# A change to a kernel

A Trainium2 kernel in Tile for eight cores. Each change is traced through the code before it is run; then its result is given, and at the end why.

## The inputs

From the reference program:

~~~python
D_MODEL = 1024
BATCH = 1
SEQ = 1024
DEPTH = 1
CHUNK = 64
N_META = 16
ATTN_HEADS = 8
ATTN_HEAD_DIM = 64
ATTN_WIDTH = ATTN_HEADS * ATTN_HEAD_DIM
Q_BLOCK = 128
SSM_WIDTH = 512
SSM_GROUP = 16
SSM_GROUPS = SSM_WIDTH // SSM_GROUP
SSM_STATE = 64
D_FF = 2816
CONV_WIDTH = 3
RMS_EPS = 1e-6
SPLITS = (ATTN_WIDTH, 2 * ATTN_WIDTH, 3 * ATTN_WIDTH, 3 * ATTN_WIDTH + ATTN_HEADS,
          3 * ATTN_WIDTH + ATTN_HEADS + SSM_WIDTH)
IN_WIDTH = 3 * ATTN_WIDTH + ATTN_HEADS + SSM_WIDTH + 2 * D_MODEL
kernel_name = "hybrid_fox_s5_convffn_meta"
_drawn_inputs = setup_float32
def setup_float32(seed: int = 0) -> dict:
    key = jax.random.key(0)
    ks = jax.random.split(key, 24)
    f32 = jnp.float32
    n = lambda k, shape, s: jax.random.normal(k, shape, f32) * s
    L = DEPTH
    log_dt = jax.random.uniform(ks[13], (L, SSM_GROUPS), f32, math.log(1e-3), math.log(1e-1))
    lam_im = jnp.broadcast_to(math.pi * jnp.arange(SSM_STATE, dtype=f32), (L, SSM_GROUPS, SSM_STATE))
    return {
        "x": jax.random.normal(ks[0], (BATCH, SEQ, D_MODEL), f32),
        "meta_tokens": n(ks[1], (N_META, D_MODEL), 1.0),
        "norm_mix_g": 1.0 + n(ks[2], (L, D_MODEL), 0.02),
        "w_in": n(ks[3], (L, D_MODEL, IN_WIDTH), D_MODEL ** -0.5),
        "b_forget": 2.0 + n(ks[4], (L, ATTN_HEADS), 0.5),
        "w_attn_out": n(ks[5], (L, ATTN_WIDTH, D_MODEL), ATTN_WIDTH ** -0.5),
        "ssm_lambda_re": -0.5 + n(ks[6], (L, SSM_GROUPS, SSM_STATE), 0.01),
        "ssm_lambda_im": lam_im + n(ks[7], (L, SSM_GROUPS, SSM_STATE), 0.01),
        "ssm_b_re": n(ks[8], (L, SSM_GROUPS, SSM_STATE, SSM_GROUP), (2 * SSM_GROUP) ** -0.5),
        "ssm_b_im": n(ks[9], (L, SSM_GROUPS, SSM_STATE, SSM_GROUP), (2 * SSM_GROUP) ** -0.5),
        "ssm_c_re": n(ks[10], (L, SSM_GROUPS, SSM_GROUP, SSM_STATE), SSM_STATE ** -0.5),
        "ssm_c_im": n(ks[11], (L, SSM_GROUPS, SSM_GROUP, SSM_STATE), SSM_STATE ** -0.5),
        "ssm_d": n(ks[12], (L, SSM_WIDTH), 1.0),
        "ssm_log_dt": log_dt,
        "w_glu": n(ks[14], (L, SSM_WIDTH, 2 * D_MODEL), SSM_WIDTH ** -0.5),
        "w_o": n(ks[15], (L, D_MODEL, D_MODEL), D_MODEL ** -0.5),
        "norm_ffn_g": 1.0 + n(ks[16], (L, D_MODEL), 0.02),
        "w_ffn_up": n(ks[17], (L, D_MODEL, 2 * D_FF), D_MODEL ** -0.5),
        "ffn_conv_w": n(ks[18], (L, CONV_WIDTH, 2 * D_FF), CONV_WIDTH ** -0.5),
        "ffn_conv_b": n(ks[19], (L, 2 * D_FF), 0.01),
        "w_ffn_down": n(ks[20], (L, D_FF, D_MODEL), D_FF ** -0.5),
        "norm_final_g": 1.0 + n(ks[21], (D_MODEL,), 0.02),
    }
def setup_float32(seed=0):
    import zlib
    import numpy as np
    out = dict(_drawn_inputs(seed))
    spreads = {}
    factors = {'norm_mix_g': 6.29,
     'ssm_lambda_re': 8.0,
     'ssm_lambda_im': 2.953,
     'ssm_b_re': 4.144,
     'ssm_b_im': 4.179,
     'ssm_c_re': 4.199,
     'ssm_c_im': 4.172,
     'ssm_log_dt': 3.037,
     'norm_ffn_g': 4.012,
     'ffn_conv_b': 8.0,
     'norm_final_g': 2.747}
    for name, (base, spread) in spreads.items():
        noise = np.random.default_rng([zlib.crc32(name.encode()), seed]).standard_normal(out[name].shape)
        drawn = base * np.exp(spread * noise) if base else spread * noise
        out[name] = __import__('jax').numpy.asarray(drawn.astype(out[name].dtype))
    for name, factor in factors.items():
        out[name] = (out[name] * factor).astype(out[name].dtype)
    return out
def setup_inputs():
    return {k: jnp.asarray(v).astype(jnp.bfloat16) for k, v in setup_float32(0).items()}
~~~

## The kernel

This version passes the check below. Parts that the changes do not touch are left out, as marked.

~~~python
import math
from concourse import bass, mybir
from concourse.masks import make_identity
BF = mybir.dt.bfloat16
F32 = mybir.dt.float32
ACT = mybir.ActivationFunctionType
ALU = mybir.AluOpType
AX = mybir.AxisListType
D = 1024
L = 1040
NM = 16
# ... lines 12 to 18 stand in the diff
TILES = [(128 * i, min(128, L - 128 * i)) for i in range(9)]
CH = [(0, 512), (512, 512), (1024, 16)]
R3 = [(0, 3), (3, 3), (6, 2)]
DEP = mybir.DependencyInfo(mybir.DependencyClass.Sync, mybir.DependencyReason.DATA)
def _ins(i):
    return getattr(i, 'ins', i)
def input_shard_spec():
    return {}
def kernel(tc, ins, outs):
    nc = tc.nc
    V, S, G, T, SY = nc.vector, nc.scalar, nc.gpsimd, nc.tensor, nc.sync
    pid = nc.partition_id()
    out = outs[0]
    from contextlib import ExitStack
    es = ExitStack()
    with es:
        sb = es.enter_context(tc.tile_pool(name="sb", bufs=1))
        cur = [sb]
        def tl(shape, dt, name, pool=None, **kw):
            return (pool or cur[0]).tile(shape, dt, name=name, **kw)
        kw = dict(allow_slow_non_contiguous=True)
        gx = tl([128, 2, 8, 130], BF, "gx")
        az = tl([128, 8, 130], BF, "az")
        xnT = tl([128, KT, L], BF, "xnT")
        og = xnT[:].rearrange("p a b -> p (a b)")[:, 0 : 8 * D].rearrange("p (a d) -> p a d", a=8)
        def ovl(ap2, lo, n):
            a = ap2[:, lo : lo + n]
            return bass.AP(a.tensor, a.offset, [list(a.ap[0]), [128, 8], [1, n]])
        def a2a(dst, src, sem, acq):
            inc = cc.remote_dma_broadcast_einops(dst, src, remote_sem=sem, rearrange="R p S f -> S p R f")
            cc.wait_inc(sem, inc, acquire=[acq])
        ident = tl([128, 128], BF, "ident")
        make_identity(nc, ident[:])
        ones_f = tl([128, 128], F32, "ones_f")
        V.memset(ones_f[:], 1.0)
        ones_b = tl([128, 128], BF, "ones_b")
        V.memset(ones_b[:], 1.0)
        tri = tl([128, 128], F32, "tri")
        G.affine_select(out=tri[:], in_=ones_f[:], pattern=[[1, 128]], compare_op=ALU.is_ge, fill=0.0, base=0, channel_multiplier=-1)
# ... lines 58 to 60 left out
        G.affine_select(out=msk[:], in_=zer[:], pattern=[[-1, 128]], compare_op=ALU.is_ge, fill=NEG, base=0, channel_multiplier=1)
        epsb = tl([128, 1], F32, "epsb")
        V.memset(epsb[:], EPS)
        idx = tl([128, 147], F32, "idx")
# ... lines 65 to 69 left out
        gmr = tl([8, 2, 128], BF, "gmr")
        S.dma_start(out=gmr[:, 0], in_=ins["norm_mix_g"].rearrange("o (k p) -> (o k) p", p=128))
        w_in = ins["w_in"][0].rearrange("(k p) n -> p k n", p=128)
        wall = tl([128, KT, 514], BF, "wall")
        V.memset(wall[:, :, 193:194], 0.0)
        SY.dma_start_transpose(out=xnT[:, :, 16:144], in_=x[0:128, :])
        SY.dma_start_transpose(out=xnT[:, :, 0:16], in_=meta[:, :])
        SY.dma_start_transpose(out=xnT[:, :, 144:272], in_=x[128:256, :])
        for lo, hi in ((256, 512), (512, 768), (768, 1024)):
            SY.dma_start_transpose(out=xnT[:, :, 16 + lo : 16 + hi], in_=x[lo:hi, :])
        for dst, base in ((0, 0), (64, 512), (128, 1024), (194, 1544)):
            S.dma_start(out=wall[:, :, dst : dst + 64], in_=w_in[:, :, bass.ds(pid * 64 + base, 64)])
        S.dma_start(out=wall[:, :, 192:193], in_=w_in[:, :, bass.ds(pid + 1536, 1)], **kw)
        lre = tl([128, 2], BF, "lre")
        lim = tl([128, 2], BF, "lim")
        ldt = tl([128, 2], BF, "ldt")
        bre = tl([128, 2, 16], BF, "bre")
        bim = tl([128, 2, 16], BF, "bim")
        cre = tl([32, 2, 64], BF, "cre")
        cim = tl([32, 2, 64], BF, "cim")
        g4 = bass.ds(pid * 4, 4)
        for h in range(2):
            src = ins["ssm_log_dt"][:, g4].rearrange("o (p g) -> o g p", g=2)[:, h, :]
            G.dma_start(out=ldt[64 * h : 64 * h + 64, :], in_=src.to_broadcast([64, 2]), **kw)
        G.dma_start(out=lre[:], in_=ins["ssm_lambda_re"][0, g4, :].rearrange("(p g) n -> (g n) p", g=2), **kw)
        G.dma_start(out=lim[:], in_=ins["ssm_lambda_im"][0, g4, :].rearrange("(p g) n -> (g n) p", g=2), **kw)
        G.dma_start(out=bre[:], in_=ins["ssm_b_re"][0, g4].rearrange("(p g) n c -> (g n) p c", g=2), **kw)
        G.dma_start(out=bim[:], in_=ins["ssm_b_im"][0, g4].rearrange("(p g) n c -> (g n) p c", g=2), **kw)
# ... lines 98 to 108 stand in the diff
                in_=w_in[:, :, bass.ds(pid * 128 + 2056 + 1024 * j, 128)],
            )
        wat = tl([128, 4, D], BF, "wat")
        wgl = tl([128, 4, 2 * D], BF, "wgl")
        wo = tl([128, 8, D], BF, "wo")
        for h in range(2):
            SY.dma_start(out=wgl[:, 2 * h : 2 * h + 2], in_=ins["w_glu"][0, 256 * h : 256 * h + 256].rearrange("(k p) n -> p k n", p=128))
        SY.dma_start(out=wat[:], in_=ins["w_attn_out"][0].rearrange("(k p) n -> p k n", p=128))
        cvr = tl([44, 4, 128], BF, "cvr")
        SY.dma_start(out=cvr[:, 0:3], in_=ins["ffn_conv_w"][0].rearrange("j (f p) -> f j p", p=128))
        SY.dma_start(out=cvr[:, 3], in_=ins["ffn_conv_b"][0].rearrange("(f p) -> f p", p=128))
        SY.dma_start(out=gmr[:, 1], in_=ins["norm_ffn_g"].rearrange("o (k p) -> (o k) p", p=128))
        gl = tl([128, D], BF, "gl")
        SY.dma_start(out=gl[:], in_=ins["norm_final_g"].rearrange("(o d) -> o d", o=1).to_broadcast([128, D]), **kw)
        for h in range(2):
            SY.dma_start(out=wo[:, 4 * h : 4 * h + 4], in_=ins["w_o"][0, 512 * h : 512 * h + 512].rearrange("(k p) n -> p k n", p=128))
# ... lines 125 to 128 left out
        def fetch(o, i):
# ... lines 130 to 132 left out
            sent.append(d)
        for g in range(NF // 2):
            rv = rg.tile([128, KT, 256], BF, name="rg")
            fetch(rv[:], w_up[:, :, 256 * g : 256 * g + 256])
            rt = rg.tile([128, KT, 256], BF, name="rg")
            fetch(rt[:], w_up[:, :, 2816 + 256 * g : 3072 + 256 * g])
            rw = rg.tile([128, 2, D], BF, name="rg")
            fetch(rw[:], ins["w_ffn_down"][0, 256 * g : 256 * g + 256, :].rearrange("(t p) n -> p t n", p=128))
            ring.append((rv, rt, rw))
        psA = tc.tile_pool(name="psA", bufs=2, space=bass.MemoryType.PSUM)
        ps = psA.__enter__()
        def two():
            return ps.tile([128, 2, 512], F32, name="two")
        def one(dt=F32, w=512):
            return ps.tile([128, w], dt, name="one")
        def other(dt=F32, w=512):
# ... lines 149 to 334 stand in the diff
                        pu[32 * j : 32 * j + 32, p, 0:260],
                        lhsT=wall[:, k, 194 + 32 * p : 226 + 32 * p],
                        rhs=xnT[:, k, j::4],
                        start=(k == 0),
# ... lines 339 to 353 stand in the diff
            for h in range(2):
# ... lines 355 to 371 stand in the diff
            G.tensor_tensor(tt1[:, :, 0:m, :], A, pa.unsqueeze(3).to_broadcast([128, 2, m, 32]), ALU.mult)
            G.tensor_tensor(tt2[:, :, 0:m, :], B, pb.unsqueeze(3).to_broadcast([128, 2, m, 32]), ALU.mult)
# ... lines 374 to 472 stand in the diff
            qs = slice(p0, w)
# ... lines 474 to 512 stand in the diff
        fp = es.enter_context(tc.tile_pool(name="fp", bufs=3, reuse_waits="tile"))
        psB = es.enter_context(tc.tile_pool(name="psB", bufs=6, space=bass.MemoryType.PSUM, reuse_waits="tile"))
        def one(dt=F32, w=512):
            return psB.tile([128, w], dt, name="o")
        cvf = tl([128, 4, 44], F32, "cvf")
        gff = tl([128, KT], F32, "gff")
        pt = one(BF, 1024)
        for j in range(4):
            T.transpose(pt[:, 44 * j : 44 * j + 44], cvr[:, j], ident[0:44, 0:44])
        T.transpose(pt[:, 176:184], gmr[:, 1], ident[0:8, 0:8])
        V.tensor_copy(cvf[:], pt[:, 0:176].rearrange("a (j f) -> a j f", j=4))
        V.tensor_copy(gff[:], pt[:, 176:184])
        aa2 = tl([128, 4, 130], BF, "aa2")
        zz2 = tl([128, 4, 130], BF, "zz2")
        for h in range(2):
            V.tensor_copy(zz2[64 * h : 64 * h + 64], az[64:128, h::2, :])
# ... lines 529 to 531 left out
        for m in range(8):
            pb = one()
            for half in range(2):
                for r in range(4):
                    c0 = D * half + 128 * m
# ... lines 537 to 550 left out
        sq = tl([128, 8, 130], BF, "sq2")
# ... lines 552 to 557 left out
        pn = one()
# ... lines 559 to 570 left out
        py = psB.tile([128, 2, 512], F32, name="py", bufs=1)
# ... lines 572 to 613 left out
        fo = tl([128, D], BF, "fo")
        for c in range(2):
            V.scalar_tensor_tensor(fo[:, 512 * c : 512 * c + 512], py[:, c, :], fr[:], gl[:, 512 * c : 512 * c + 512], ALU.mult, ALU.mult)
        inc = cc.remote_dma_broadcast_einops(og, fo[:], remote_sem=sems[3], repeat="R p f -> S p R f")
        cc.wait_inc(sems[3], inc, acquire=[xnT[:]])
        SY.dma_start(out=out[0].rearrange("(r p) d -> p r d", p=128), in_=og)
~~~

## The check

Each version is built for the chip and then run in the instruction-level simulator with its race detector on. The run must end, and the outputs must be finite and agree with the reference within bounds. A version can fail by a data race, a semaphore race, a deadlock, NaN or inf, wrong values, a read of memory that it has not written, or a refusal by the build. The simulator fills memory that was never written with NaN and refuses most reads of bytes that still belong to an earlier tile. Tile gives a tile its slot at its first write; tiles of one tag take their slots in the order in which the code first writes them, while other ready work may be reordered; a deadlock over slots is found when the kernel is built.

## Change 1, to the kernel above

~~~diff
--- before.py
+++ after.py
@@ -12,7 +12,7 @@
 KT = 8
 CH4 = [(0, 272), (272, 256), (528, 256), (784, 256)]
 NF = 22
-NRING = 15
+NRING = 12
 EPS = 1e-6
 MAGIC = 12582912.0
 NEG = -1e30
@@ -98,11 +98,11 @@
         for t, nm in ((cre, "ssm_c_re"), (cim, "ssm_c_im")):
             for p in range(2):
                 src = ins[nm][0, bass.ds(pid * 4 + 2 * p, 2)].rearrange("g c n -> c g n")
-                G.dma_start(out=t[16 * p : 16 * p + 16], in_=src, **kw)
+                SY.dma_start(out=t[16 * p : 16 * p + 16], in_=src, **kw)
         bfg = tl([128, 1], BF, "bfg")
-        G.dma_start(out=bfg[:], in_=ins["b_forget"][:, bass.ds(pid, 1)].to_broadcast([128, 1]), **kw)
+        SY.dma_start(out=bfg[:], in_=ins["b_forget"][:, bass.ds(pid, 1)].to_broadcast([128, 1]), **kw)
         dc1 = tl([32, 2], BF, "dc1")
-        G.dma_start(out=dc1[:], in_=ins["ssm_d"][0, bass.ds(pid * 64, 64)].rearrange("(p h) -> h p", p=2), **kw)
+        SY.dma_start(out=dc1[:], in_=ins["ssm_d"][0, bass.ds(pid * 64, 64)].rearrange("(p h) -> h p", p=2), **kw)
         for j in range(2):
             SY.dma_start(
                 out=wall[:, :, 258 + 128 * j : 386 + 128 * j],
@@ -149,186 +149,207 @@
             return ps.tile([128, w], dt, name="other")
         tm_cm = tc.tile_pool(name="tm", bufs=1)
         tm = tm_cm.__enter__()
-        xp_cm = tc.tile_pool(name="xp", bufs=1)
-        xp = xp_cm.__enter__()
         cur[0] = tm
+        ms = tc.manual_schedule()
+        ms.__enter__()
+        def flat(t):
+            return t[:].rearrange("a b c -> a (b c)")
+        def bc(col, n):
+            return col.unsqueeze(2).to_broadcast([col.shape[0], 2, n])
         NI = 147
-        lr = tl([128, 2], F32, "lr")
-        li = tl([128, 2], F32, "li")
-        V.tensor_copy(lr[:], lre[:])
-        V.tensor_copy(li[:], lim[:])
-        dt = tl([128, 2], F32, "dt")
-        S.activation(dt[:], ldt[:], ACT.Exp)
-        aa = tl([128, 2], F32, "aa")
-        V.tensor_tensor(aa[:], lr[:], dt[:], ALU.mult)
+        f2 = [128, 2]
+        gmf = tl([128, KT], F32, "gmf")
+        gm8 = tl([128, KT], F32, "gm8")
+        lr, li, dt, aa, th, thn, u1, qa, qb, den, qre, qim = (
+            tl(f2, F32, n) for n in "lr li dt aa th thn u1 qa qb den qre qim".split()
+        )
         mag = tl([128, 2, NI], F32, "mag")
-        for p in range(2):
-            S.activation(mag[:, p, :], idx[:], ACT.Exp, scale=aa[:, p : p + 1])
-        th = tl([128, 2], F32, "th")
-        thn = tl([128, 2], F32, "thn")
-        V.scalar_tensor_tensor(th[:], li[:], 1.0 / (2.0 * math.pi), dt[:], ALU.mult, ALU.mult)
-        V.tensor_scalar(thn[:], th[:], MAGIC, MAGIC, ALU.add, ALU.subtract)
-        V.tensor_tensor(th[:], th[:], thn[:], ALU.subtract)
-        ang = tl([128, 2, 2, NI], F32, "ang", xp)
-        angn = tl([128, 2, 2, NI], F32, "angn", xp)
-        for p in range(2):
-            for q in range(2):
-                V.tensor_scalar(ang[:, q, p, :], idx[:], th[:, p : p + 1], 0.25 * q, ALU.mult, ALU.add)
-        V.tensor_scalar(angn[:], ang[:], MAGIC, MAGIC, ALU.add, ALU.subtract)
-        V.tensor_tensor(ang[:], ang[:], angn[:], ALU.subtract)
+        ang = tl([128, 2, 2, NI], F32, "ang")
+        angn = tl([128, 2, 2, NI], F32, "angn")
         sn = tl([128, 2, 2, NI], F32, "sn")
-        S.activation(sn[:], ang[:], ACT.Sin, scale=6.283185)
         sink = sn[:, 0, :, 9:139]
         cosk = sn[:, 1, :, 9:139]
         pw = tl([128, 2, 2, 17], F32, "pw")
         npw = tl([128, 2, 2, 17], F32, "npw")
-        for q in range(2):
-            G.tensor_tensor(pw[:, q, :, 0:9], mag[:, :, 0:9], sn[:, q, :, 0:9], ALU.mult)
-            G.tensor_tensor(pw[:, q, :, 9:17], mag[:, :, 139:147], sn[:, q, :, 139:147], ALU.mult)
-        G.tensor_scalar(npw[:], pw[:], -1.0, None, ALU.mult)
-        u1 = tl([128, 2], F32, "u1")
         v1 = pw[:, 0, :, 1]
-        qa = tl([128, 2], F32, "qa")
-        qb = tl([128, 2], F32, "qb")
-        den = tl([128, 2], F32, "den")
-        qre = tl([128, 2], F32, "qre")
-        qim = tl([128, 2], F32, "qim")
-        V.tensor_scalar(u1[:], pw[:, 1, :, 1], -1.0, None, ALU.add)
-        V.tensor_tensor(qa[:], lr[:], lr[:], ALU.mult)
-        V.tensor_tensor(qb[:], li[:], li[:], ALU.mult)
-        V.tensor_tensor(den[:], qa[:], qb[:], ALU.add)
-        V.reciprocal(den[:], den[:])
-        V.tensor_tensor(qa[:], u1[:], lr[:], ALU.mult)
-        V.tensor_tensor(qb[:], v1, li[:], ALU.mult)
-        V.tensor_tensor(qa[:], qa[:], qb[:], ALU.add)
-        V.tensor_tensor(qre[:], qa[:], den[:], ALU.mult)
-        V.tensor_tensor(qa[:], v1, lr[:], ALU.mult)
-        V.tensor_tensor(qb[:], u1[:], li[:], ALU.mult)
-        V.tensor_tensor(qa[:], qa[:], qb[:], ALU.subtract)
-        V.tensor_tensor(qim[:], qa[:], den[:], ALU.mult)
-        cc = es.enter_context(
-            tc.collective(
-                replica_groups=[list(range(8))],
-                sems=4,
-                shared_outs=[gx[:], az[:], xnT[:]],
-            )
-        )
-        sems = list(cc.sems)
-        gmf = tl([128, KT], F32, "gmf")
-        gm8 = tl([128, KT], F32, "gm8")
-        pt = one(BF, 1024)
-        T.transpose(pt[:, 0:8], gmr[:, 0], ident[0:8, 0:8])
-        V.tensor_copy(gmf[:], pt[:, 0:8])
-        V.tensor_scalar(gm8[:], gmf[:], 0.125, None, ALU.mult)
-        for k in range(KT):
-            V.tensor_scalar(wall[:, k, 0:64], wall[:, k, 0:64], gm8[:, k : k + 1], None, ALU.mult)
-            V.tensor_scalar(wall[:, k, 64:128], wall[:, k, 64:128], gmf[:, k : k + 1], None, ALU.mult)
+        bm = tl([128, 2, 2, 2, 16], F32, "bm")
+        bmb = tl([128, 2, 2, 32], BF, "bmb")
+        cm = tl([128, 2, 2, 2, 16], F32, "cm")
+        tb = tl([128, 2, 2, 16], F32, "tb")
+        cl = tl([128, 2, 2, 12, 32], BF, "cl")
+        bv = tl([128, 2, 2, 8, 32], BF, "bv")
+        tt1 = tl([128, 2, 9, 32], F32, "tt1")
+        tt2 = tl([128, 2, 9, 32], F32, "tt2")
         q1 = tl([128, L], BF, "q1")
         k1 = tl([128, L], BF, "k1")
         q2 = tl([128, L], BF, "q2")
         k2 = tl([128, L], BF, "k2")
         rsB = tl([128, L], F32, "rsB")
         rs = tl([128, 9], F32, "rs")
-        V.memset(rs[:], 1.0)
-        for c, (c0, n) in enumerate(CH4):
-            sq = xp.tile([128, KT, 272], BF, name="sq", bufs=2)
-            if c % 2 == 0:
-                V.tensor_tensor(sq[:, :, 0:n], xnT[:, :, c0 : c0 + n], xnT[:, :, c0 : c0 + n], ALU.mult)
+        va = tl([128, 9, 64], BF, "va")
+        zf = tl([128, 9], F32, "zf")
+        lf = tl([128, 9], F32, "lf")
+        l1 = tl([128, 9], F32, "l1")
+        bff = tl([128, 1], F32, "bff")
+        rsU = tl([128, 260], F32, "rsU")
+        ub = tl([128, 2, 260], BF, "ub")
+        gt = tl([128, 2, L], BF, "gt")
+        azs = tl([128, L], BF, "azs")
+        w1 = tl([128, 2, 2, 2, 128], BF, "w1")
+        w3 = tl([128, 2, 2, 128], BF, "w3")
+        dcf = tl([128, 2], F32, "dcf")
+        st = tl([128, 2, 2, 131], BF, "st")
+        xs = tl([128, 2, 260], F32, "xs")
+        m1, m2, ya, yb, sa, sbt = (tl([128, 2, 130], F32, n) for n in "m1 m2 ya yb sa sbt".split())
+        nm = tl([128, 10], F32, "nm")
+        dena = tl([128, 10], F32, "dena")
+        xlT = sb.tile([128, 8, 130], BF, name="xlT")
+        for t, v in ((rs, 1.0), (zf, 0.0), (bm, 0.0), (cm, 0.0)):
+            V.memset(t[:], v)
+        V.memset(cl[:, :, :, 0:3, :], 0.0)
+        V.memset(st[:, :, :, 0:1], 0.0)
+        V.memset(q1[64:67, :], 1.0)
+        pt = one(BF, 1024)
+        T.transpose(pt[:, 0:8], gmr[:, 0], ident[0:8, 0:8])
+        V.tensor_copy(gmf[:], pt[:, 0:8])
+        V.tensor_scalar(gm8[:], gmf[:], 0.125, None, ALU.mult)
+        S.activation(dt[:], ldt[:], ACT.Exp)
+        for k in range(KT):
+            V.tensor_scalar(wall[:, k, 0:64], wall[:, k, 0:64], gm8[:, k : k + 1], None, ALU.mult)
+            V.tensor_scalar(wall[:, k, 64:128], wall[:, k, 64:128], gmf[:, k : k + 1], None, ALU.mult)
+        sqs = {}
+        def square(c, eng):
+            c0, n = CH4[c]
+            sqs[c] = tm.tile([128, KT, 272], BF, name="sq", bufs=2)
+            a = xnT[:, :, c0 : c0 + n]
+            if eng is S:
+                S.activation(sqs[c][:, :, 0:n], a, ACT.Square)
             else:
-                S.activation(sq[:, :, 0:n], xnT[:, :, c0 : c0 + n], ACT.Square)
-            pq = one()
-            for k in range(KT):
-                T.matmul(pq[:, 0:n], lhsT=wall[:, k, 0:128], rhs=xnT[:, k, c0 : c0 + n], start=(k == 0), stop=(k == KT - 1))
-            pn = other()
-            for k in range(KT):
-                T.matmul(pn[:, 0:n], lhsT=ones_b[:], rhs=sq[:, k, 0:n], start=(k == 0), stop=(k == KT - 1))
-            S.activation(rsB[:, c0 : c0 + n], pn[:, 0:n], ACT.Abs_reciprocal_sqrt, scale=1.0 / D, bias=epsb[:])
-            qk = tm.tile([128, 272], F32, name="qk", bufs=2)
-            sl = slice(c0, c0 + n)
-            V.tensor_tensor(qk[:, 0:n], pq[:, 0:n], rsB[:, sl], ALU.mult)
-            S.copy(q1[:, sl], qk[:, 0:n])
-            V.tensor_tensor(q2[:, sl], qk[:, 0:n], q1[:, sl], ALU.subtract)
-            V.tensor_copy(k1[0:64, sl], q1[64:128, sl])
-            V.tensor_copy(k2[0:64, sl], q1[64:128, sl])
-            V.tensor_copy(k2[64:128, sl], q2[64:128, sl])
-            V.tensor_copy(q2[64:128, sl], q1[0:64, sl])
-            G.memset(q1[64:67, sl], 1.0)
+                V.tensor_tensor(sqs[c][:, :, 0:n], a, a, ALU.mult)
+        square(0, V)
+        square(1, S)
+        V.tensor_copy(lr[:], lre[:])
+        V.tensor_copy(li[:], lim[:])
+        V.tensor_tensor(aa[:], lr[:], dt[:], ALU.mult)
+        V.scalar_tensor_tensor(th[:], li[:], 1.0 / (2.0 * math.pi), dt[:], ALU.mult, ALU.mult)
+        V.tensor_scalar(thn[:], th[:], MAGIC, MAGIC, ALU.add, ALU.subtract)
+        V.tensor_tensor(th[:], th[:], thn[:], ALU.subtract)
+        for p in range(2):
+            S.activation(mag[:, p, :], idx[:], ACT.Exp, scale=aa[:, p : p + 1])
+        for p in range(2):
+            for q in range(2):
+                V.tensor_scalar(ang[:, q, p, :], idx[:], th[:, p : p + 1], 0.25 * q, ALU.mult, ALU.add)
+        V.tensor_scalar(angn[:], ang[:], MAGIC, MAGIC, ALU.add, ALU.subtract)
+        V.tensor_tensor(ang[:], ang[:], angn[:], ALU.subtract)
+        S.activation(sn[:], ang[:], ACT.Sin, scale=6.283185)
+        V.tensor_tensor(qa[:], lr[:], lr[:], ALU.mult)
+        V.tensor_tensor(qb[:], li[:], li[:], ALU.mult)
+        V.tensor_tensor(den[:], qa[:], qb[:], ALU.add)
+        V.reciprocal(den[:], den[:])
         for k in range(KT):
             V.tensor_scalar(wall[:, k, 128:258], wall[:, k, 128:258], gmf[:, k : k + 1], None, ALU.mult)
-        pc = one()
-        for i, (p0, n) in enumerate(TILES):
-            T.matmul(pc[0:n, i : i + 1], lhsT=rsB[0:1, p0 : p0 + n], rhs=ones_f[0:1, 0:1], start=True, stop=True)
-        V.tensor_copy(rs[:, 0:8], pc[:, 0:8])
-        V.tensor_copy(rs[0:16, 8:9], pc[0:16, 8:9])
-        va = tl([128, 9, 64], BF, "va")
-        zf = tl([128, 9], F32, "zf")
-        V.memset(zf[:], 0.0)
-        for t0, nt in ((0, 5), (5, 4)):
-            pv = one()
+        pqs = []
+        def proj(c):
+            c0, n = CH4[c]
+            if c % 2 == 0:
+                pqs.append(two())
+            pq = pqs[-1][:, c % 2, 0:n]
+            for k in range(KT):
+                T.matmul(pq, lhsT=wall[:, k, 0:128], rhs=xnT[:, k, c0 : c0 + n], start=(k == 0), stop=(k == KT - 1))
+        def ssq(c):
+            c0, n = CH4[c]
+            pn = (one, other)[c % 2]()
+            for k in range(KT):
+                T.matmul(pn[:, 0:n], lhsT=ones_b[:], rhs=sqs[c][:, k, 0:n], start=(k == 0), stop=(k == KT - 1))
+            S.activation(rsB[:, c0 : c0 + n], pn[:, 0:n], ACT.Abs_reciprocal_sqrt, scale=1.0 / D, bias=epsb[:])
+        qks = {}
+        def qmul(c):
+            c0, n = CH4[c]
+            qks[c] = tm.tile([128, 272], F32, name="qk", bufs=3)
+            V.tensor_tensor(qks[c][:, 0:n], pqs[c // 2][:, c % 2, 0:n], rsB[:, c0 : c0 + n], ALU.mult)
+            S.copy(q1[0:64, c0 : c0 + n], qks[c][0:64, 0:n])
+            S.copy(k2[0:64, c0 : c0 + n], qks[c][64:128, 0:n])
+        def qsplit(c):
+            c0, n = CH4[c]
+            sl = slice(c0, c0 + n)
+            V.tensor_tensor(q2[0:64, sl], qks[c][0:64, 0:n], q1[0:64, sl], ALU.subtract)
+            V.tensor_copy(k2[64:128, sl], k2[0:64, sl])
+            V.tensor_tensor(k2[64:128, sl], qks[c][64:128, 0:n], k2[64:128, sl], ALU.subtract)
+            V.tensor_copy(k1[0:64, sl], k2[0:64, sl])
+            V.tensor_copy(q2[64:128, sl], q1[0:64, sl])
+        proj(0)
+        ssq(0)
+        proj(1)
+        ssq(1)
+        square(2, V)
+        proj(2)
+        ssq(2)
+        square(3, V)
+        proj(3)
+        ssq(3)
+        for q in range(2):
+            G.tensor_tensor(pw[:, q, :, 0:9], mag[:, :, 0:9], sn[:, q, :, 0:9], ALU.mult)
+            G.tensor_tensor(pw[:, q, :, 9:17], mag[:, :, 139:147], sn[:, q, :, 139:147], ALU.mult)
+        G.tensor_scalar(npw[:], pw[:], -1.0, None, ALU.mult)
+        pvs = []
+        for t0, nt, mk in ((0, 5, one), (5, 4, other)):
+            pv = mk()
             for i in range(t0, t0 + nt):
                 p0, n = TILES[i]
                 o = pv[0:n, 65 * (i - t0) : 65 * (i - t0) + 65]
                 for k in range(KT):
                     T.matmul(o, lhsT=xnT[:, k, p0 : p0 + n], rhs=wall[:, k, 128:193], start=(k == 0), stop=(k == KT - 1))
+            pvs.append((t0, nt, pv))
+        pc = one()
+        for i, (p0, n) in enumerate(TILES):
+            T.matmul(pc[0:n, i : i + 1], lhsT=rsB[0:1, p0 : p0 + n], rhs=ones_f[0:1, 0:1], start=True, stop=True)
+        qmul(0)
+        qmul(1)
+        qsplit(0)
+        qmul(2)
+        qsplit(1)
+        qmul(3)
+        V.tensor_copy(rs[:, 0:8], pc[:, 0:8])
+        V.tensor_copy(rs[0:16, 8:9], pc[0:16, 8:9])
+        V.tensor_copy(bff[:], bfg[:])
+        vparts = []
+        for t0, nt, pv in pvs:
             pvv = pv[:, 0 : 65 * nt].rearrange("a (c e) -> a c e", e=65)
             for n, a, b in ((128, 0, nt if t0 == 0 else 3),) + (((16, 3, 4),) if t0 else ()):
-                ts = slice(t0 + a, t0 + b)
-                V.tensor_tensor(zf[0:n, ts], pvv[0:n, a:b, 64], rs[0:n, ts], ALU.mult)
-                V.tensor_tensor(va[0:n, ts, :], pvv[0:n, a:b, 0:64], rs[0:n, ts].unsqueeze(2).to_broadcast([n, b - a, 64]), ALU.mult)
-        bff = tl([128, 1], F32, "bff")
-        V.tensor_copy(bff[:], bfg[:])
+                vparts.append((n, pvv[0:n, a:b], slice(t0 + a, t0 + b), b - a))
+        for n, pz, ts, w in vparts:
+            V.tensor_tensor(zf[0:n, ts], pz[:, :, 64], rs[0:n, ts], ALU.mult)
+        S.activation(l1[:, 0:1], zf[:, 0:1], ACT.Softplus)
         V.tensor_scalar(zf[:], zf[:], bff[:], None, ALU.add)
-        lf = tl([128, 9], F32, "lf")
-        l1 = tl([128, 9], F32, "l1")
         S.activation(l1[:], zf[:], ACT.Softplus, scale=-1.0)
-        V.tensor_scalar(lf[:], l1[:], -1.0, None, ALU.mult)
+        for n, pz, ts, w in vparts:
+            V.tensor_tensor(va[0:n, ts, :], pz[:, :, 0:64], rs[0:n, ts].unsqueeze(2).to_broadcast([n, w, 64]), ALU.mult)
         V.memset(zf[:], 0.0)
-        V.tensor_copy(zf[:, 0:8], lf[:, 0:8])
-        V.tensor_copy(zf[0:16, 8:9], lf[0:16, 8:9])
-        pc = one()
-        T.matmul(pc[:, 0:9], lhsT=tri[:], rhs=zf[:], start=True, stop=True)
-        T.matmul(pc[:, 16:25], lhsT=ones_f[:], rhs=zf[:], start=True, stop=True)
+        V.tensor_scalar(zf[:, 0:8], l1[:, 0:8], -1.0, None, ALU.mult)
+        V.tensor_scalar(zf[0:16, 8:9], l1[0:16, 8:9], -1.0, None, ALU.mult)
+        for k in range(KT):
+            V.tensor_scalar(wall[:, k, 258:514], wall[:, k, 258:514], gmf[:, k : k + 1], None, ALU.mult)
+        qsplit(2)
+        qsplit(3)
+        gq = []
+        def gate_mm(j, c):
+            c0, n = CH4[c]
+            pg = (other, one)[len(gq) % 2]()
+            for k in range(KT):
+                T.matmul(pg[:, 0:n], lhsT=wall[:, k, 258 + 128 * j : 386 + 128 * j], rhs=xnT[:, k, c0 : c0 + n], start=(k == 0), stop=(k == KT - 1))
+            gq.append((j, c, pg))
+        def gate_ev(i):
+            j, c, pg = gq[i]
+            c0, n = CH4[c]
+            gs = tm.tile([128, 272], F32, name="gs", bufs=2)
+            V.tensor_tensor(gs[:, 0:n], pg[:, 0:n], rsB[:, c0 : c0 + n], ALU.mult)
+            S.activation(gt[:, j, c0 : c0 + n], gs[:, 0:n], ACT.Tanh, scale=0.5)
         tot = tl([128, 9], F32, "tot")
         inc_ = tl([128, 9], F32, "inc_")
-        V.tensor_copy(tot[:], pc[:, 16:25])
-        V.tensor_tensor_scan(inc_[:], ones_f[:, 0:9], tot[:], 0.0, ALU.mult, ALU.add)
         ncum = tl([128, 9], F32, "ncum")
-        V.tensor_tensor(inc_[:], tot[:], inc_[:], ALU.subtract)
-        V.tensor_tensor(ncum[:], inc_[:], pc[:, 0:9], ALU.subtract)
         sp = tl([128, 9, 3], BF, "sp")
-        for j in range(3):
-            V.tensor_copy(sp[:, :, j], ncum[:])
-            if j < 2:
-                V.tensor_tensor(ncum[:], ncum[:], sp[:, :, j], ALU.subtract)
-        for lo, tiles in ((0, range(0, 4)), (512, range(4, 8)), (1024, range(8, 9))):
-            pr = one()
-            w = 0
-            for i in tiles:
-                p0, n = TILES[i]
-                T.matmul(pr[64:67, p0 - lo : p0 - lo + n], lhsT=sp[0:n, i, :], rhs=ident[0:n, 0:n], start=True, stop=True)
-                w += n
-            V.tensor_copy(k1[64:67, lo : lo + w], pr[64:67, 0:w])
-        for k in range(KT):
-            V.tensor_scalar(wall[:, k, 258:514], wall[:, k, 258:514], gmf[:, k : k + 1], None, ALU.mult)
-        gt = tl([128, 2, L], BF, "gt")
-        for j in range(2):
-            for c0, n in CH4:
-                pg = one() if (c0 // 256) % 2 else other()
-                for k in range(KT):
-                    T.matmul(pg[:, 0:n], lhsT=wall[:, k, 258 + 128 * j : 386 + 128 * j], rhs=xnT[:, k, c0 : c0 + n], start=(k == 0), stop=(k == KT - 1))
-                gs = tm.tile([128, 272], F32, name="gs", bufs=2)
-                V.tensor_tensor(gs[:, 0:n], pg[:, 0:n], rsB[:, c0 : c0 + n], ALU.mult)
-                S.activation(gt[:, j, c0 : c0 + n], gs[:, 0:n], ACT.Tanh, scale=0.5)
-        inc = 0
-        for j in range(2):
-            inc += cc.remote_dma_broadcast_einops(gx[:, j], ovl(gt[:, j], 14, 130), remote_sem=sems[0], rearrange="R p S f -> S p R f")
-        cc.wait_inc(sems[0], inc, acquire=[gx[:]])
-        rsU = tl([128, 260], F32, "rsU")
-        for j in range(4):
-            V.tensor_copy(rsU[32 * j : 32 * j + 32, :], rsB[32 * j : 32 * j + 32, j::4])
-        ub = tl([128, 2, 260], BF, "ub")
         pu = two()
-        for p in range(2):
+        def umm(p):
             for k in range(KT):
                 for j in range(4):
                     T.matmul(
@@ -339,15 +360,58 @@
                         stop=(k == KT - 1),
                         tile_position=(0, 32 * j),
                     )
+        umm(0)
+        umm(1)
+        gate_mm(0, 0)
+        pk = one()
+        gq.append(None)
+        T.matmul(pk[:, 0:9], lhsT=tri[:], rhs=zf[:], start=True, stop=True)
+        T.matmul(pk[:, 16:25], lhsT=ones_f[:], rhs=zf[:], start=True, stop=True)
+        for j in range(4):
+            V.tensor_copy(rsU[32 * j : 32 * j + 32, :], rsB[32 * j : 32 * j + 32, j::4])
+        V.tensor_copy(tot[:], pk[:, 16:25])
+        gate_ev(0)
+        gate_mm(0, 1)
+        V.tensor_tensor_scan(inc_[:], ones_f[:, 0:9], tot[:], 0.0, ALU.mult, ALU.add)
         V.tensor_tensor(ub[:], pu[:, 0:2, 0:260], rsU[:].unsqueeze(1).to_broadcast([128, 2, 260]), ALU.mult)
-        bm = tl([128, 2, 2, 2, 16], F32, "bm")
-        bmb = tl([128, 2, 2, 32], BF, "bmb")
-        cm = tl([128, 2, 2, 2, 16], F32, "cm")
-        V.memset(bm[:], 0.0)
-        V.memset(cm[:], 0.0)
-        tb = tl([128, 2, 2, 16], F32, "tb")
-        def bc(col, n):
-            return col.unsqueeze(2).to_broadcast([col.shape[0], 2, n])
+        V.tensor_tensor(inc_[:], tot[:], inc_[:], ALU.subtract)
+        for i in range(4):
+            V.tensor_copy(dcf[32 * i : 32 * i + 32], dc1[:])
+        V.tensor_tensor(ncum[:], inc_[:], pk[:, 0:9], ALU.subtract)
+        gate_mm(0, 2)
+        V.tensor_copy(sp[:, :, 0], ncum[:])
+        gate_ev(2)
+        V.tensor_tensor(ncum[:], ncum[:], sp[:, :, 0], ALU.subtract)
+        V.tensor_scalar(u1[:], pw[:, 1, :, 1], -1.0, None, ALU.add)
+        V.tensor_copy(sp[:, :, 1], ncum[:])
+        V.tensor_tensor(qa[:], u1[:], lr[:], ALU.mult)
+        V.tensor_tensor(ncum[:], ncum[:], sp[:, :, 1], ALU.subtract)
+        V.tensor_tensor(qb[:], v1, li[:], ALU.mult)
+        V.tensor_copy(sp[:, :, 2], ncum[:])
+        V.tensor_tensor(qa[:], qa[:], qb[:], ALU.add)
+        V.tensor_tensor(qb[:], u1[:], li[:], ALU.mult)
+        V.tensor_tensor(qre[:], qa[:], den[:], ALU.mult)
+        V.tensor_tensor(qa[:], v1, lr[:], ALU.mult)
+        gate_mm(0, 3)
+        prs = []
+        for lo, tiles in ((0, range(0, 4)), (512, range(4, 8)), (1024, range(8, 9))):
+            if lo == 0:
+                pr = two()
+            o = pr[:, 1 if lo == 512 else 0, 0:512]
+            if lo == 1024:
+                o = other()[:]
+                gq.append(None)
+            for i in tiles:
+                p0, n = TILES[i]
+                T.matmul(o[64:67, p0 - lo : p0 - lo + n], lhsT=sp[0:n, i, :], rhs=ident[0:n, 0:n], start=True, stop=True)
+            prs.append((lo, min(512, L - lo), o))
+        V.tensor_tensor(qa[:], qa[:], qb[:], ALU.subtract)
+        gate_ev(3)
+        V.tensor_tensor(qim[:], qa[:], den[:], ALU.mult)
+        lo, w, o = prs[0]
+        V.tensor_copy(k1[64:67, lo : lo + w], o[64:67, 0:w])
+        for lo, w, o in prs[1:]:
+            S.copy(k1[64:67, lo : lo + w], o[64:67, 0:w])
         for q, (b0, b1, op) in enumerate(((bre, bim, ALU.subtract), (bim, bre, ALU.add))):
             V.tensor_tensor(tb[:, 0], b0[:], bc(qre[:], 16), ALU.mult)
             V.tensor_tensor(tb[:, 1], b1[:], bc(qim[:], 16), ALU.mult)
@@ -355,17 +419,7 @@
                 hs = slice(64 * h, 64 * h + 64)
                 V.tensor_tensor(bm[hs, q, :, h, :], tb[hs, 0], tb[hs, 1], op)
         V.tensor_copy(bmb[:].rearrange("a q p c -> a (q p c)"), bm[:].rearrange("a q p h c -> a (q p h c)"))
-        for q, t in enumerate((cre, cim)):
-            pt = one(BF, 1024)
-            T.transpose(pt[:, 0:32], t[:].rearrange("a g n -> a (g n)"), ident[0:32, 0:32])
-            for h in range(2):
-                hs = slice(64 * h, 64 * h + 64)
-                V.tensor_copy(cm[hs, q, :, h, :], pt[hs, 0:32].rearrange("a (p c) -> a p c", p=2))
-        cl = tl([128, 2, 2, 12, 32], BF, "cl")
-        bv = tl([128, 2, 2, 8, 32], BF, "bv")
-        V.memset(cl[:, :, :, 0:3, :], 0.0)
-        tt1 = tl([128, 2, 9, 32], F32, "tt1", xp)
-        tt2 = tl([128, 2, 9, 32], F32, "tt2", xp)
+        gate_ev(4)
         def cpx(dst, m, a, pa, b, pb):
             A = a.rearrange("z p h c -> z p (h c)").unsqueeze(2).to_broadcast([128, 2, m, 32])
             B = b.rearrange("z p h c -> z p (h c)").unsqueeze(2).to_broadcast([128, 2, m, 32])
@@ -374,99 +428,31 @@
             G.tensor_tensor(dst, tt1[:, :, 0:m, :], tt2[:, :, 0:m, :], ALU.add)
         cpx(bv[:, 0], 8, bm[:, 0], pw[:, 1, :, 9:17], bm[:, 1], npw[:, 0, :, 9:17])
         cpx(bv[:, 1], 8, bm[:, 0], pw[:, 0, :, 9:17], bm[:, 1], pw[:, 1, :, 9:17])
+        for q, t in enumerate((cre, cim)):
+            pt = one(BF, 1024) if q else other(BF, 1024)
+            gq.append(None)
+            T.transpose(pt[:, 0:32], t[:].rearrange("a g n -> a (g n)"), ident[0:32, 0:32])
+            for h in range(2):
+                hs = slice(64 * h, 64 * h + 64)
+                S.copy(cm[hs, q, :, h, :], pt[hs, 0:32].rearrange("a (p c) -> a p c", p=2))
         cpx(cl[:, 0, :, 3:12, :], 9, cm[:, 0], pw[:, 1, :, 0:9], cm[:, 1], npw[:, 0, :, 0:9])
         cpx(cl[:, 1, :, 3:12, :], 9, cm[:, 0], npw[:, 0, :, 0:9], cm[:, 1], npw[:, 1, :, 0:9])
-        xp_cm.__exit__(None, None, None)
-        ap_cm = tc.tile_pool(name="attp", bufs=1, reuse_waits="tile")
-        ap_ = ap_cm.__enter__()
-        azs = tl([128, L], BF, "azs")
-        w1 = tl([128, 2, 2, 2, 128], BF, "w1")
-        pt = one(BF, 1024)
-        for q in range(2):
-            for p in range(2):
-                for b in range(2):
-                    o = 128 * (4 * q + 2 * p + b)
-                    T.transpose(pt[:, o : o + 128], bv[:, q, p, 4 * b : 4 * b + 4, :].rearrange("a s c -> a (s c)"), ident[:])
-        V.tensor_copy(w1[:].rearrange("a q p b m -> a (q p b m)"), pt[:])
-        w3 = tl([128, 2, 2, 128], BF, "w3")
-        p3 = one()
-        for p in range(2):
-            for d in range(2):
-                o = 128 * (2 * p + d)
-                for q in range(2):
-                    for i in range(4):
-                        m0 = 3 + 4 * d - i
-                        T.matmul(
-                            p3[32 * i : 32 * i + 32, o : o + 128],
-                            lhsT=bmb[:, q, p, :],
-                            rhs=cl[:, q, p, m0 : m0 + 4, :].rearrange("a s c -> a (s c)"),
-                            start=(q == 0),
-                            stop=(q == 1),
-                            tile_position=(0, 32 * i),
-                        )
-        dcf = tl([128, 2], F32, "dcf")
-        for i in range(4):
-            V.tensor_copy(dcf[32 * i : 32 * i + 32], dc1[:])
-        for p in range(2):
-            V.scalar_tensor_tensor(w3[:, p, 0, :], ident[:], dcf[:, p : p + 1], p3[:, 256 * p : 256 * p + 128], ALU.mult, ALU.add)
-            V.tensor_copy(w3[:, p, 1, :], p3[:, 256 * p + 128 : 256 * p + 256])
-        px = two()
-        for q in range(2):
-            for p in range(2):
-                for b in range(2):
-                    T.matmul(px[:, q, 130 * p : 130 * p + 130], lhsT=w1[:, q, p, b, :], rhs=ub[:, p, b::2], start=(b == 0), stop=(b == 1))
-        xre = px[:, 0, 0:260].rearrange("a (p k) -> a p k", p=2)
-        xim = px[:, 1, 0:260].rearrange("a (p k) -> a p k", p=2)
-        m1 = tl([128, 2, 130], F32, "m1")
-        m2 = tl([128, 2, 130], F32, "m2")
-        ya = tl([128, 2, 130], F32, "ya")
-        yb = tl([128, 2, 130], F32, "yb")
-        sa = tl([128, 2, 130], F32, "sa")
-        sbt = tl([128, 2, 130], F32, "sbt")
-        V.tensor_tensor(m1[:], xre, cosk, ALU.mult)
-        V.tensor_tensor(m2[:], xim, sink, ALU.mult)
-        V.tensor_tensor(ya[:], m1[:], m2[:], ALU.add)
-        V.tensor_tensor(m1[:], xim, cosk, ALU.mult)
-        V.tensor_tensor(m2[:], xre, sink, ALU.mult)
-        V.tensor_tensor(yb[:], m1[:], m2[:], ALU.subtract)
-        for p in range(2):
-            rho = mag[:, p, 8:9].to_broadcast([128, 130])
-            V.tensor_tensor_scan(sa[:, p, :], rho, ya[:, p, :], 0.0, ALU.mult, ALU.add)
-            V.tensor_tensor_scan(sbt[:, p, :], rho, yb[:, p, :], 0.0, ALU.mult, ALU.add)
-        st = tl([128, 2, 2, 131], BF, "st")
-        V.memset(st[:, :, :, 0:1], 0.0)
-        V.tensor_tensor(m1[:], sa[:], cosk, ALU.mult)
-        V.tensor_tensor(m2[:], sbt[:], sink, ALU.mult)
-        V.tensor_tensor(st[:, 0, :, 1:131], m1[:], m2[:], ALU.subtract)
-        V.tensor_tensor(m1[:], sa[:], sink, ALU.mult)
-        V.tensor_tensor(m2[:], sbt[:], cosk, ALU.mult)
-        V.tensor_tensor(st[:, 1, :, 1:131], m1[:], m2[:], ALU.add)
-        for b3, nq in ((0, 3), (3, 3), (6, 2)):
-            py = one()
-            for qi in range(b3, b3 + nq):
-                b, j = qi // 4, qi % 4
-                js = slice(32 * j, 32 * j + 32)
-                for p in range(2):
-                    o = py[64 + 32 * p : 96 + 32 * p, 130 * (qi - b3) : 130 * (qi - b3) + 130]
-                    tp = (0, 64 + 32 * p)
-                    for q in range(2):
-                        T.matmul(o, lhsT=cl[:, q, p, 4 + 4 * b + j, :], rhs=st[:, q, p, 0:130], start=(q == 0), stop=False, tile_position=tp)
-                    for b2 in range(b + 1):
-                        T.matmul(o, lhsT=w3[:, p, b - b2, js], rhs=ub[:, p, b2::2], start=False, stop=(b2 == b), tile_position=tp)
-            S.activation(
-                azs[64:128, :].rearrange("a (k q) -> a q k", q=8)[:, b3 : b3 + nq, :],
-                py[64:128, 0 : 130 * nq].rearrange("a (q k) -> a q k", q=nq),
-                ACT.Gelu_apprx_tanh,
+        cc = es.enter_context(
+            tc.collective(
+                replica_groups=[list(range(8))],
+                sems=4,
+                shared_outs=[gx[:], az[:], xnT[:]],
             )
-        a2a(az[64:128], ovl(azs[64:128, :], 14, 130), sems[1], az[64:128])
-        nm = tl([128, 10], F32, "nm")
-        den = tl([128, 10], F32, "den_a")
-        for i, (p0, n) in enumerate(TILES):
+        )
+        sems = list(cc.sems)
+        Ss, Ps, PTs, Os = {}, {}, {}, {}
+        def scores(i):
+            p0, n = TILES[i]
             w = p0 + n
             wt_ = min(w, 1024)
             pS = two()
-            pSf = pS[:].rearrange("a b c -> a (b c)")
-            segs = [(pSf, c0, min(wt_, c0 + 512), 0) for c0 in range(0, wt_, 512)]
+            pX = None
+            segs = [(flat(pS), c0, min(wt_, c0 + 512), 0) for c0 in range(0, wt_, 512)]
             if w > 1024:
                 pX = other()
                 segs.append((pX, 1024, w, 1024))
@@ -474,39 +460,156 @@
             for pt_, c0, c1, off in segs:
                 dg = c1 == w
                 o = pt_[0:n, c0 - off : c1 - off]
-                T.matmul(o, lhsT=q1[0:67, qs], rhs=k1[0:67, c0:c1], start=True, stop=False)
-                T.matmul(o, lhsT=q2[:, qs], rhs=k2[:, c0:c1], start=False, stop=not dg)
+                T.matmul(o, lhsT=q2[:, qs], rhs=k2[:, c0:c1], start=True, stop=False)
+                T.matmul(o, lhsT=q1[0:67, qs], rhs=k1[0:67, c0:c1], start=False, stop=not dg)
                 if dg:
                     T.matmul(pt_[0:n, p0 - off : w - off], lhsT=ident[0:n, 0:n], rhs=msk[0:n, 0:n], start=False, stop=True)
-            V.tensor_reduce(nm[0:n, i : i + 1], pSf[0:n, 0:wt_], AX.X, ALU.max, negate=True)
-            P = ap_.tile([128, L], BF, name="P", bufs=3)
+            Ss[i] = (pS, pX, n, w, wt_)
+        def soft(i):
+            pS, pX, n, w, wt_ = Ss[i]
+            pSf = flat(pS)
+            a = nm[0:n, i : i + 1]
+            V.tensor_reduce(a, pSf[0:n, 0:wt_], AX.X, ALU.max, negate=True)
+            P = Ps[i] = tm.tile([128, L], BF, name="P", bufs=3)
+            if pX is not None:
+                V.tensor_reduce(nm[0:n, 9:10], pX[0:n, 0 : w - 1024], AX.X, ALU.max, negate=True)
+                V.tensor_tensor(a, a, nm[0:n, 9:10], ALU.min)
+                S.activation(P[0:n, 1024:w], pX[0:n, 0 : w - 1024], ACT.Exp, bias=a, accum_out=dena[0:n, 9:10])
+            S.activation(P[0:n, 0:wt_], pSf[0:n, 0:wt_], ACT.Exp, bias=a, accum_out=dena[0:n, i : i + 1])
+        def scale(i):
+            n, w = Ss[i][2], Ss[i][3]
+            d = dena[0:n, i : i + 1]
             if w > 1024:
-                V.tensor_reduce(nm[0:n, 9:10], pX[0:n, 0 : w - 1024], AX.X, ALU.max, negate=True)
-                V.tensor_tensor(nm[0:n, i : i + 1], nm[0:n, i : i + 1], nm[0:n, 9:10], ALU.min)
-                S.activation(P[0:n, 1024:w], pX[0:n, 0 : w - 1024], ACT.Exp, bias=nm[0:n, i : i + 1], accum_out=den[0:n, 9:10])
-            S.activation(P[0:n, 0:wt_], pSf[0:n, 0:wt_], ACT.Exp, bias=nm[0:n, i : i + 1], accum_out=den[0:n, i : i + 1])
-            if w > 1024:
-                V.tensor_tensor(den[0:n, i : i + 1], den[0:n, i : i + 1], den[0:n, 9:10], ALU.add)
-            V.reciprocal(den[0:n, i : i + 1], den[0:n, i : i + 1])
-            V.tensor_scalar(P[0:n, 0:w], P[0:n, 0:w], den[0:n, i : i + 1], None, ALU.mult)
+                V.tensor_tensor(d, d, dena[0:n, 9:10], ALU.add)
+            V.reciprocal(d, d)
+            V.tensor_scalar(Ps[i][0:n, 0:w], Ps[i][0:n, 0:w], d, None, ALU.mult)
+        def tr(i):
+            n = TILES[i][1]
             pT = one(BF, 1024)
             for j in range(i + 1):
                 k0, kn = TILES[j]
-                T.transpose(pT[0:kn, n * j : n * j + n], P[0:n, k0 : k0 + kn], ident[0:n, 0:n])
-            PT = ap_.tile([128, 1024], BF, name="PT", bufs=3)
+                T.transpose(pT[0:kn, n * j : n * j + n], Ps[i][0:n, k0 : k0 + kn], ident[0:n, 0:n])
+            PT = PTs[i] = tm.tile([128, 1024], BF, name="PT", bufs=3)
             nb = min(i + 1, 8)
-            (V.tensor_copy if i % 4 == 1 else S.copy)(PT[:, 0 : n * nb], pT[:, 0 : n * nb])
+            S.copy(PT[:, 0 : n * nb], pT[:, 0 : n * nb])
             if i == 8:
-                V.tensor_copy(PT[0:16, 128:144], pT[0:16, 128:144])
+                S.copy(PT[0:16, 128:144], pT[0:16, 128:144])
+        def pv_(i):
+            p0, n = TILES[i]
             pO = other()
             for j in range(i + 1):
                 kn = TILES[j][1]
-                T.matmul(pO[0:64, 0:n], lhsT=va[0:kn, j, :], rhs=PT[0:kn, n * j : n * j + n], start=(j == 0), stop=(j == i))
-            V.tensor_copy(azs[0:64, p0:w], pO[0:64, 0:n])
+                T.matmul(pO[0:64, 0:n], lhsT=va[0:kn, j, :], rhs=PTs[i][0:kn, n * j : n * j + n], start=(j == 0), stop=(j == i))
+            V.tensor_copy(azs[0:64, p0 : p0 + n], pO[0:64, 0:n])
+        def s5_w1():
+            pt = one(BF, 1024)
+            for q in range(2):
+                for p in range(2):
+                    for b in range(2):
+                        o = 128 * (4 * q + 2 * p + b)
+                        T.transpose(pt[:, o : o + 128], bv[:, q, p, 4 * b : 4 * b + 4, :].rearrange("a s c -> a (s c)"), ident[:])
+            S.copy(w1[:].rearrange("a q p b m -> a (q p b m)"), pt[:])
+        def s5_px():
+            px = two()
+            for q in range(2):
+                for p in range(2):
+                    for b in range(2):
+                        T.matmul(px[:, q, 130 * p : 130 * p + 130], lhsT=w1[:, q, p, b, :], rhs=ub[:, p, b::2], start=(b == 0), stop=(b == 1))
+            S.copy(xs[:], px[:, :, 0:260])
+            xre = xs[:, 0].rearrange("a (p k) -> a p k", p=2)
+            xim = xs[:, 1].rearrange("a (p k) -> a p k", p=2)
+            G.tensor_tensor(m1[:], xre, cosk, ALU.mult)
+            G.tensor_tensor(m2[:], xim, sink, ALU.mult)
+            G.tensor_tensor(ya[:], m1[:], m2[:], ALU.add)
+            G.tensor_tensor(m1[:], xim, cosk, ALU.mult)
+            G.tensor_tensor(m2[:], xre, sink, ALU.mult)
+            G.tensor_tensor(yb[:], m1[:], m2[:], ALU.subtract)
+        def s5_scan():
+            for p in range(2):
+                rho = mag[:, p, 8:9].to_broadcast([128, 130])
+                V.tensor_tensor_scan(sa[:, p, :], rho, ya[:, p, :], 0.0, ALU.mult, ALU.add)
+                V.tensor_tensor_scan(sbt[:, p, :], rho, yb[:, p, :], 0.0, ALU.mult, ALU.add)
+            G.tensor_tensor(m1[:], sa[:], cosk, ALU.mult)
+            G.tensor_tensor(m2[:], sbt[:], sink, ALU.mult)
+            G.tensor_tensor(st[:, 0, :, 1:131], m1[:], m2[:], ALU.subtract)
+            G.tensor_tensor(m1[:], sa[:], sink, ALU.mult)
+            G.tensor_tensor(m2[:], sbt[:], cosk, ALU.mult)
+            G.tensor_tensor(st[:, 1, :, 1:131], m1[:], m2[:], ALU.add)
+        def s5_w3():
+            p3 = other()
+            for p in range(2):
+                for d in range(2):
+                    o = 128 * (2 * p + d)
+                    for q in range(2):
+                        for i in range(4):
+                            m0 = 3 + 4 * d - i
+                            T.matmul(
+                                p3[32 * i : 32 * i + 32, o : o + 128],
+                                lhsT=bmb[:, q, p, :],
+                                rhs=cl[:, q, p, m0 : m0 + 4, :].rearrange("a s c -> a (s c)"),
+                                start=(q == 0),
+                                stop=(q == 1),
+                                tile_position=(0, 32 * i),
+                            )
+            for p in range(2):
+                V.scalar_tensor_tensor(w3[:, p, 0, :], ident[:], dcf[:, p : p + 1], p3[:, 256 * p : 256 * p + 128], ALU.mult, ALU.add)
+                V.tensor_copy(w3[:, p, 1, :], p3[:, 256 * p + 128 : 256 * p + 256])
+        def s5_y():
+            pys = []
+            for b3, nq, mk in ((0, 3, one), (3, 3, other), (6, 2, one)):
+                py = mk()
+                for qi in range(b3, b3 + nq):
+                    b, j = qi // 4, qi % 4
+                    js = slice(32 * j, 32 * j + 32)
+                    for q in range(2):
+                        for p in range(2):
+                            T.matmul(
+                                py[64 + 32 * p : 96 + 32 * p, 130 * (qi - b3) : 130 * (qi - b3) + 130],
+                                lhsT=cl[:, q, p, 4 + 4 * b + j, :], rhs=st[:, q, p, 0:130], start=(q == 0), stop=False, tile_position=(0, 64 + 32 * p),
+                            )
+                    for b2 in range(b + 1):
+                        for p in range(2):
+                            T.matmul(
+                                py[64 + 32 * p : 96 + 32 * p, 130 * (qi - b3) : 130 * (qi - b3) + 130],
+                                lhsT=w3[:, p, b - b2, js], rhs=ub[:, p, b2::2], start=False, stop=(b2 == b), tile_position=(0, 64 + 32 * p),
+                            )
+                S.activation(
+                    azs[64:128, :].rearrange("a (k q) -> a q k", q=8)[:, b3 : b3 + nq, :],
+                    py[64:128, 0 : 130 * nq].rearrange("a (q k) -> a q k", q=nq),
+                    ACT.Gelu_apprx_tanh,
+                )
+        NT = 9
+        for t in range(NT + 3):
+            if t < NT:
+                scores(t)
+                soft(t)
+            if 0 <= t - 2 < NT:
+                pv_(t - 2)
+            if 0 <= t - 1 < NT:
+                scale(t - 1)
+                tr(t - 1)
+            if t < 4:
+                gate_mm(1, t)
+                gate_ev(len(gq) - 1)
+            if t == 3:
+                inc = 0
+                for j in range(2):
+                    inc += cc.remote_dma_broadcast_einops(gx[:, j], ovl(gt[:, j], 14, 130), remote_sem=sems[0], rearrange="R p S f -> S p R f")
+                cc.wait_inc(sems[0], inc, acquire=[gx[:]])
+            if t == 4:
+                V.tensor_copy(xlT[:], xnT[:, :, bass.ds(pid * 128 + 14, 130)])
+                s5_w1()
+            if t == 5:
+                s5_px()
+            if t == 7:
+                s5_scan()
+            if t == 6:
+                s5_w3()
+            if t == 9:
+                s5_y()
+        a2a(az[64:128], ovl(azs[64:128, :], 14, 130), sems[1], az[64:128])
         a2a(az[0:64], ovl(azs[0:64, :], 14, 130), sems[2], az[0:64])
-        xlT = sb.tile([128, 8, 130], BF, name="xlT")
-        V.tensor_copy(xlT[:], xnT[:, :, bass.ds(pid * 128 + 14, 130)])
-        ap_cm.__exit__(None, None, None)
+        ms.__exit__(None, None, None)
         tm_cm.__exit__(None, None, None)
         psA.__exit__(None, None, None)
         cur[0] = es.enter_context(tc.tile_pool(name="lt", bufs=1, reuse_waits="tile"))
~~~

### Trace

1. The hunks, in order.
   - `NRING = 15` becomes 12: slots of tag `rg`, 4096 bytes per partition each.
   - The small loads of `cre`, `cim`, `bfg`, `dc1` move from the GpSimd queue to SP.
   - Pool `xp` goes; its tiles join `tm`, and `ms = tc.manual_schedule()` opens. All tiles are declared first; `sq`, `qk`, `gs` rotate in `tm`.
   - The q/k split, v, forget gate, gates, S5 preparation and `cc` are reordered over the PSUM tags `two`, `one`, `other`.
   - The `pu` loop becomes `umm(p)`; `rsU`, `dcf`, `sp`, `pr` interleave with gate work.
   - `cm` is evacuated by ScalarE; pool `attp` goes; S5 becomes functions.
   - Attention is a software pipeline over `t` in 0..11; the sends on `sems[0]` and `sems[1]` and the `xlT` copy move.

2. Space. Each tile is padded to 32 bytes. In `sb`: gx 4160, az 2080, xnT 16640, ident/ones/tri 1536, about 512 for `zer` and `msk` (declarations unseen), epsb/idx/gmr 1152, wall 8224, small loads 800, wat 8192, wgl 16384, wo 16384, cvr 1024, gl 2048, xlT 2080. With twelve ring slots, 49152, that makes 130368. In `tm`: scalars 448, mag 1184, ang/angn/sn 7104, pw/npw 576, bm/bmb/cm/tb 1536, cl 3072, bv 2048, tt1/tt2 4608, q1..k2 8320, rsB 4160, rs to bff 1440, rsU/ub 2112, gt 4160, azs 2080, w1/w3/dcf 3104, st 1056, xs 2080, m1..sbt 6336, nm/dena 128, sq 8704, qk 3264, gs 2176, tot..sp 256, P 6240, PT 6144. That makes 82336.
   The total is 212704. The Trainium skill's SBUF page leaves 224 minus 16 KiB, about 208 KiB. It fits narrowly on these assumptions. The fit is extremely close, and the unseen lines could move it.

3. Moved DMAs: no cast and no accumulate, bf16 to bf16, so an SP issue is legal. The ring still holds 33 tiles against 12 slots. Before, 33 against 15 also waited on later readers; lines 125 to 132 are left out, so the queue used for the refills is not known. Twelve slots hold four whole groups of three.

4. PSUM: `two` takes four banks, `one` and `other` two each, eight in all. Does program order ever ask for a slot before its readers? Tag `one`: pt, pn0, pn2, pv0, pc, pk, gate (0,2), the `cim` transpose. pc takes pn2's slot after its ACTIVATE; pk takes pc's after the `rs` copies; gate (0,2) takes pv0's after both `vparts` loops; the `cim` transpose takes pk's after `ncum`.

5. Tag `other`: pn1, pn3, pv1, g(0,0), g(0,1), g(0,3), the 1024 piece of `prs`, the `cre` transpose. g(0,1) needs pv1, already read; g(0,3) needs g(0,0), read by `gate_ev(0)`; the 1024 piece needs g(0,1), read by `gate_ev(2)`; the transpose needs g(0,3), read by `gate_ev(4)`, or the 1024 piece, read by `S.copy`. The indices match: `gq` is g00, None, g01, g02, g03, None, None, None, so 2, 3 and 4 name real gates. In the loop lengths 8 to 11 alternate, each evacuated at once.

6. Tag `two`: pq0, pq1, pu, pr, pS0. pu waits for `qmul(1)`, pr for `qmul(3)`, pS0 for `ub`, all earlier. At `t == 5`, px follows `soft(5)` and takes pS4's slot; scores(6) takes pS5's. At `t == 9`, `s5_y` takes one, other, one: the third reuses pT(8), whose `S.copy` calls precede it. No cyclic slot wait arises.

7. SBUF rotation: `qmul(3)` needs the slot of `qks[0]`, last read by `qsplit(0)`, which precedes it. `square(2)` follows `ssq(0)` and `square(3)` follows `ssq(1)`. P and PT have three slots: P(3) at t=3 needs P(0), last read by `tr(0)` at t=1.

8. Is the high/low split still right? `q1[0:64]` is q high, `k2[0:64]` k high. `V.tensor_copy(k2[64:128, sl], k2[0:64, sl])`, then subtraction from `qks[c][64:128, 0:n]`, gives k low in place, both inputs starting at partition 64. `q2` holds q low over q high. So `q2·k2` is qlo·khi + qhi·klo, and `q1·k1` adds qhi·khi plus the bias rows. `q1[64:67]` is set by the memset, `k1[64:67]` by V for `prs[0]` and by S for the others, all before scores(0). The sums agree.

9. Forget gate: the early Softplus into `l1[:, 0:1]` is overwritten by the full one; `zf` was zeroed, so no unwritten byte is read. After the second memset, `zf[0:16, 8:9]` alone carries the last tile.

10. PSUM accumulation. In scores, the `q2` matmul has `start=True`, the `q1` and mask matmuls accumulate; segments 0 and 512 sit in separate banks and 1024 in `pX`. In `s5_y`, p = 0 and p = 1 start in quadrants 64 and 96; the PSUM page makes zero regions bank by quadrant, so neither clears the other's sum. The next qi starts after both groups end.

11. Engine legality: GpSimd reads `xs`, not `px`, so the rotation stays in SBUF; `xs` is filled by `S.copy(xs[:], px[:, :, 0:260])`. The V operations on `pu`, `pk`, `pq` take one PSUM tensor each. Rows 64:67 start on a quadrant.

12. Last tile, t=8: n=16, w=1040; `pX` is allocated, `nm` columns 8 and 9 are written before `ALU.min`. `scale(8)` adds `dena` column 9 at t=9; `tr(8)` fills `PT[0:16, 128:144]`; `pv_(8)` runs at t=10; t=11 does nothing.

13. Sends: `gt` is complete at t=3 after `gate_ev` of (1,3). `azs[64:128]` is complete at t=9, `azs[0:64]` at t=10, and both sends follow the loop. Could a peer write `og` over `xnT` while `xlT` is copied? Each core's `az[0:64]` send needs V's late `azs` copies, which follow the `xlT` copy on V's strict FIFO; peers need that send before `fo`, and `acquire=[xnT[:]]` guards the same bytes. Whether `cc` under `manual_schedule` gives its ready signals early enough is not visible; each core runs one program order, and no printed line shows a cycle.

14. No certain fault emerges. The thinnest places are the narrow SBUF margin and the collective inside the manual schedule. The riskiest new access is `qmul(3)` reusing the first `qk` slot, closed by `qsplit(0)` standing before it. The forecast is a pass, with a build refusal for space the likeliest alternative.

Verdict before the run: it passes the check (chance of passing: 66 in 100).

### Result

The version passed the check.

## Why change 1 passed

A near version failed with a data race:

~~~text
concourse.bass_interp.WorkerRaceCondition: Worker process crashed during simulation: 1 (exit code 1), 2 (exit code 1), 3 (exit code 1), 4 (exit code 1), 5 (exit code 1), 6 (exit code 1), 7 (exit code 1), 8 (exit code 1)
Worker 1 raised bass_rust.RaceCondition: Multi-core race on xnT_106: prior op issued by core 0, current op issued by core 5 (detected on core 0)
WRITE(xnT_106) without proper synchronization with prior op READ(xnT_106) which is core 0 DVE instruction #195, but this WRITE is only synchronized with core 0 DVE instructions through #194.
[cut]
~~~

From that version to this one:

~~~diff
--- before.py
+++ after.py
@@ -598,4 +598,5 @@
                 cc.wait_inc(sems[0], inc, acquire=[gx[:]])
             if t == 4:
+                V.tensor_copy(xlT[:], xnT[:, :, bass.ds(pid * 128 + 14, 130)])
                 s5_w1()
             if t == 5:
@@ -609,5 +610,4 @@
         a2a(az[64:128], ovl(azs[64:128, :], 14, 130), sems[1], az[64:128])
         a2a(az[0:64], ovl(azs[0:64, :], 14, 130), sems[2], az[0:64])
-        V.tensor_copy(xlT[:], xnT[:, :, bass.ds(pid * 128 + 14, 130)])
         ms.__exit__(None, None, None)
         tm_cm.__exit__(None, None, None)
~~~

The risky point is the remote write into `xnT`. `og` is a view of `xnT`, and `cc.remote_dma_broadcast_einops(og, fo[:], ...)` lets each core push into every core's `xnT`. So each core's `xlT` read must finish before any peer's push. `cc.wait_inc(sems[3], inc, acquire=[xnT[:]])` cannot ensure that: a declared wait holds only this core's later accesses (settled from the tools' source).

The order comes from the copy at `t == 4`. On VectorE it precedes `V.tensor_copy(azs[0:64, ...])` in `pv_` for the later tiles. The `az[0:64]` send reads `azs`, and each peer needs that data before it can form `fo`. A peer's push therefore implies that the copy is done.

The near version issued the copy after both `a2a` calls. Its message says that core 5's WRITE was synchronized with core 0 DVE instructions through #194 only, while the READ was #195. Instruction #195 is the late `xlT` copy: the message calls it a DVE READ of `xnT`, and that copy is the only line moved between the two versions. #194 is likely the last VectorE work that the send depended on. Nothing carried the copy's completion to the peers. Moving that one line closes the race.

On a chip. No chip run of this version is shown, and a pass in the simulator leaves that open.

The trace in hindsight. Step 13 decided it: it asked the right question and gave the chain of `xlT` copy, late `azs` copies, `az[0:64]` send, peers' `fo`. One part is false: "`acquire=[xnT[:]]` guards the same bytes". That wait binds only this core's later accesses and cannot hold a peer's push behind an earlier read here; the near version had the same `acquire` and still raced. Step 14 called the `qk` slot the riskiest new access; its closure by `qsplit(0)` holds, but the run that failed points to `xnT`. Step 1's "All tiles are declared first" is also false, without effect on the result: `tot`, `inc_`, `ncum` and `sp` are declared after the gate functions, and `sq`, `qk`, `gs`, `P` and `PT` where they are used.

Step 2's sums recount to 130368, 82336 and 212704, narrowly under about 208 KiB. They rest on unseen `zer` and `msk`; step 3's ring refills rest on left-out lines. The pass settles the space, ring-slot and collective-readiness doubts for the check.

To carry over. When a compute read of a buffer that peers later overwrite is moved, check that it precedes, on its engine, work that a send of this core depends on, one whose data each peer needs before that overwrite; an `acquire=` on the receiving core does not protect an earlier read.
